# A change to a kernel

A Trainium2 kernel in raw Bass. Each change is traced through the code before it is run; then its result is given, and at the end why.

## The inputs

From the reference program:

~~~python
D_MODEL = 2048
BATCH = 1
SEQ = 256
DEPTH = 1
DEC_BATCH = 8
DEC_SEQ = 4
PAST_LEN = 256
PAGE_SIZE = 128
N_HEADS = 16
HEAD_DIM = 64
D_ATTN = N_HEADS * HEAD_DIM
D_CONV = 1024
CONV_W = 3
D_FF = ((8 * D_MODEL // 3 + 255) // 256) * 256
Q_BLOCK = 128
RMS_EPS = 1e-6
ATTN_SCALE = HEAD_DIM ** -0.5
FORGET_BIAS_INIT = 4.0
IN_SIZES = (D_ATTN, D_ATTN, D_ATTN, N_HEADS, D_CONV, D_CONV, D_CONV, D_MODEL, D_MODEL)
N_IN = sum(IN_SIZES)
kernel_name = "fox_shortconv_gated_hybrid_step"
_drawn_inputs = setup_inputs
def setup_inputs(seed: int = 0) -> dict:
    key = jax.random.key(seed)
    ks = jax.random.split(key, 24)
    n_pages = PAST_LEN // PAGE_SIZE
    n_pool = (DEC_BATCH * n_pages * 5) // 4
    nrm = lambda k, shape, s=1.0: jax.random.normal(k, shape, jnp.float32) * s
    page_table = jax.random.permutation(ks[0], n_pool)[:DEC_BATCH * n_pages]
    page_table = page_table.reshape(DEC_BATCH, n_pages).astype(jnp.int32)
    return {
        "x_prompt": nrm(ks[1], (BATCH, SEQ, D_MODEL)),
        "x_sample": nrm(ks[2], (DEC_BATCH, DEC_SEQ, D_MODEL)),
        "cache_k": nrm(ks[3], (DEPTH, n_pool, PAGE_SIZE, N_HEADS, HEAD_DIM)),
        "cache_v": nrm(ks[4], (DEPTH, n_pool, PAGE_SIZE, N_HEADS, HEAD_DIM)),
        "cache_logf": jax.nn.log_sigmoid(FORGET_BIAS_INIT + nrm(ks[5], (DEPTH, n_pool, PAGE_SIZE, N_HEADS), 0.5)),
        "state_conv": nrm(ks[6], (DEPTH, DEC_BATCH, CONV_W - 1, D_CONV)),
        "page_table": page_table,
        "c_prompt": nrm(ks[7], (BATCH, D_MODEL)),
        "c_sample": nrm(ks[8], (DEC_BATCH, D_MODEL)),
        "w_ada": nrm(ks[9], (DEPTH, D_MODEL, 6 * D_MODEL), 0.5 * D_MODEL ** -0.5),
        "b_ada": nrm(ks[10], (DEPTH, 6 * D_MODEL), 0.02),
        "g_pre1": 1.0 + nrm(ks[11], (DEPTH, D_MODEL), 0.02),
        "w_in": nrm(ks[12], (DEPTH, D_MODEL, N_IN), D_MODEL ** -0.5),
        "b_f": FORGET_BIAS_INIT + nrm(ks[13], (DEPTH, N_HEADS), 0.5),
        "w_conv": nrm(ks[14], (DEPTH, CONV_W, D_CONV), CONV_W ** -0.5),
        "w_oa": nrm(ks[15], (DEPTH, D_ATTN, D_MODEL), D_ATTN ** -0.5),
        "w_ob": nrm(ks[16], (DEPTH, D_CONV, D_MODEL), D_CONV ** -0.5),
        "w_o": nrm(ks[17], (DEPTH, D_MODEL, D_MODEL), D_MODEL ** -0.5),
        "g_post1": 1.0 + nrm(ks[18], (DEPTH, D_MODEL), 0.02),
        "g_pre2": 1.0 + nrm(ks[19], (DEPTH, D_MODEL), 0.02),
        "w_ffn_in": nrm(ks[20], (DEPTH, D_MODEL, 2 * D_FF), D_MODEL ** -0.5),
        "w_ffn_out": nrm(ks[21], (DEPTH, D_FF, D_MODEL), D_FF ** -0.5),
        "g_post2": 1.0 + nrm(ks[22], (DEPTH, D_MODEL), 0.02),
    }
def setup_inputs(seed=0):
    import zlib
    import numpy as np
    out = dict(_drawn_inputs(seed))
    spreads = {}
    factors = {'cache_logf': 8.0, 'g_post1': 8.0, 'g_pre2': 23.221, 'g_post2': 33.091}
    for name, (base, spread) in spreads.items():
        noise = np.random.default_rng([zlib.crc32(name.encode()), seed]).standard_normal(out[name].shape)
        drawn = base * np.exp(spread * noise) if base else spread * noise
        out[name] = __import__('jax').numpy.asarray(drawn.astype(out[name].dtype))
    for name, factor in factors.items():
        out[name] = (out[name] * factor).astype(out[name].dtype)
    return out
~~~

## The kernel

This version passes the check below. Parts that the changes do not touch are left out, as marked.

~~~python
from contextlib import ExitStack, contextmanager
import numpy as np
import concourse.bass as bass
import concourse.mybir as mybir
from concourse.alu_op_type import AluOpType as ALU
F32 = mybir.dt.float32
F32R = mybir.dt.float32r
I32 = mybir.dt.int32
ACT = mybir.ActivationFunctionType
AX = mybir.AxisListType
P = 128
EPS = 1e-6
MASKED = -1e30
RAW = 4
SPLIT = 2
SK = 4
SN = 512
MT = SN // P
class Own:
    def __init__(self, eng, sem):
        self.eng, self.sem, self.n, self.turn = eng, sem, 0, 0
    def mark(self, ins):
        ins.then_inc(self.sem, 1)
        self.n += 1
# ... lines 25 to 27 left out
    def wait(self, n=None):
# ... lines 29 to 38 left out
def layer(nc, x_prompt, x_sample, cache_k, cache_v, cache_logf, state_conv, page_table, c_prompt,
# ... lines 40 to 42 left out
    _, TP, D = x_prompt.shape
    SB, ST, _ = x_sample.shape
    TS = SB * ST
    NT = TP + TS
    _, POOL, PAGE, H, DH = cache_k.shape
# ... lines 48 to 51 left out
    DFF = w_ffn_out.shape[1]
    KT = D // P
# ... lines 54 to 56 left out
    NC = 1 + SB
    NMOD = 6
    SCALE = DH ** -0.5
    PAST = NPG * PAGE
    assert PAGE == P and NPG == 2 and DH == 64 and TP == 2 * P and CW == 3 and KT == 16
    assert KA == 8 and KC == 8 and NT <= 512 and KF == 11 * SK and SB == 8 and ST == 4
    CQ, CK, CV = 0, DA, 2 * DA
    CF = 3 * DA
    CU = CF + H
    CB, CC = CU + DC, CU + 2 * DC
    CGA = CU + 3 * DC
# ... lines 68 to 75 stand in the diff
    N_O = N_MIX + MIXES * PER_MIX
    PER_O = KT // SK
    N_F1 = N_O + MIXES * PER_O
    F1S = DFF // SN
    PER_F1 = 2 * KT // SK
# ... lines 81 to 87 stand in the diff
    G_QKV = G_B1 + 1
    G_MIX = G_QKV + 3 * HALVES
    G_O = G_MIX + 4 * MIXES
# ... lines 91 to 93 left out
    BT = KT - MT
    R_PAGES = N_MIX // RAW
    PAGE_TURNS = SB // 2
    R_MIX = R_PAGES + NPG * PAGE_TURNS
# ... lines 98 to 105 stand in the diff
    A_QKV = A_B1 + 1
    ADA_MAIN = A_QKV + len(ADA_AT)
    O_ADA = 3
# ... lines 109 to 115 stand in the diff
    Q_X1 = Q_O + KT
    Q_F = Q_X1 + PIECES
    M_O = 0
# ... lines 119 to 124 left out
    ROW_BANK = (4, 5, 4, 5, 6, 7, 6, 7, 2, 3, 7, 2)
    KEYS = PAST + TS
    CT = KA // 2
    ctx = ExitStack()
    with ctx:
        def sem(name):
            return ctx.enter_context(nc.semaphore(name))
# ... lines 132 to 146 left out
        mods = place("mods", [P, NMOD * KT, NC])
        modA = place("modA", [P, KT, NC])
        modG = place("modG", [P, KT, NC])
        cT = place("cT", [P, KT, 32])
# ... lines 151 to 160 left out
        ada_sb = place("ada_sb", [P, SN])
        rstd = place("rstd", [P, NT])
        lfc = place("lfc", [P, SB, NPG, H], where=at[0] - -(-4 * NT // 32) * 32)
        raw = [place(f"raw{s}", [P, SK, SN]) for s in range(RAW)]
        off_split = at[0]
        w_hi, w_lo = zip(*[(place(f"w_hi{s}", [P, SK, SN], F32R), place(f"w_lo{s}", [P, SK, SN], F32R))
                           for s in range(SPLIT)])
        xT = place("xT", [P, KT, NT])
        off_act = at[0]
        a_hi = place("a_hi", [P, KT, NT], F32R)
        a_lo = place("a_lo", [P, KT, NT], F32R)
        R = at[0]
# ... lines 173 to 175 left out
        ada = [place(f"ada{s}", [P, SK, SN], where=R + s * SK * SN * 4) for s in range(RAW)]
# ... lines 177 to 192 left out
        xn = [place(f"xn{j}", [P, SK, NT], where=o_qkv + j * SK * NT * 4) for j in range(2)]
# ... lines 194 to 196 left out
        u_t = place("u_t", [P, MT, NT], where=o); o += MT * NT * 4
        conv = place("conv", [P, MT, NT], where=o); o += MT * NT * 4
        acc_C = place("acc_C", [P, MT, NT], where=o - MT * NT * 4)
        acc_B = place("acc_B", [P, MT, NT], where=tail)
        acc_u1 = place("acc_u1", [P, MT, NT], where=o_qkv + 3 * B_ACT8)
        acc_C1 = place("acc_C1", [P, MT, NT], where=o_qkv + 3 * B_ACT8 + MT * NT * 4)
        acc_half = (u_t, acc_C, acc_B, acc_u1, acc_C1)
# ... lines 204 to 218 left out
        after = place("after", [P, P], where=R + 3 * DA * 4 + TP * 4)
# ... lines 220 to 258 left out
        bank = [ctx.enter_context(nc.psum_tensor(f"bank{b}", [P, 512], F32)) for b in range(8)]
        s_c, s_rows, s_bf, s_x, s_wf, s_table, s_lfc = (sem(n) for n in (
            "c_in", "rows_in", "bf_in", "x_in", "wf_in", "table_in", "lfc_in"))
        raw_full = [sem(f"raw_full{s}") for s in range(RAW)]
        ada_full = [sem(f"ada_full{s}") for s in range(RAW)]
        ada_t_full = [sem(f"ada_t_full{s}") for s in range(RAW)]
        s_out, s_kout = sem("out_done"), sem("kout_done")
        raw_turn, mm_turn, ada_turn, bank_turn = (sem(n) for n in (
            "raw_turn", "mm_turn", "ada_turn", "bank_turn"))
        hi_done = sem("hi_done")
        act_hi, act_lo = sem("act_hi"), sem("act_lo")
        consts, c_sigm, c_silu, cT_ps, cT_ready = (sem(n) for n in (
            "consts", "c_sigm", "c_silu", "cT_ps", "cT_ready"))
        rows_ps, vec_ready, x_ps = sem("rows_ps"), sem("vec_ready"), sem("x_ps")
        ada_copied, ada_T, ada_mods = (sem(n) for n in ("ada_copied", "ada_T", "ada_mods"))
        sq_done, sqr_done, ms_ps, ms_done, root_done, x1_done, x1A_done, f_done = (sem(n) for n in (
# ... lines 275 to 281 stand in the diff
        wf_hi_done, wf_split = sem("wf_hi_done"), sem("wf_split")
        s_zout = sem("zout_done")
        fixed, cleared, pool_sel, sums_ready = (sem(n) for n in ("fixed", "cleared", "pool_sel", "sums_ready"))
        z_ready, z_ps, z_out = sem("z_ready"), sem("z_ps"), sem("z_out")
        z_made, y_made = sem("z_made"), sem("y_made")
        rowT_ps, rowT_a, rowT_d, suf_ps, suf_done, sufT_ps, sufT_done = (sem(n) for n in (
            "rowT_ps", "rowT_a", "rowT_d", "suf_ps", "suf_done", "sufT_ps", "sufT_done"))
        S_ps, S_max, S_exp, S_norm, PT_ps, PT_out, O_ps, O_hi, O_lo = (
            sem(n) for n in ("S_ps", "S_max", "S_exp", "S_norm", "PT_ps", "PT_out", "O_ps", "O_hi", "O_lo"))
        sK_ps, sK_a, sK_d, sK_new, sQ, sS_ps, sS_max, sS_exp, sS_norm, sP_ps, sP_out, sO_sb, sOT, sO_hi, sO_lo = (
            sem(n) for n in ("sK_ps", "sK_a", "sK_d", "sK_new", "sQ", "sS_ps", "sS_max", "sS_exp", "sS_norm",
                             "sP_ps", "sP_out", "sO_sb", "sOT", "sO_hi", "sO_lo"))
        page_used = sem("page_used")
        y_ps, y_out, y_out_d, s_yout = sem("y_ps"), sem("y_out"), sem("y_out_d"), sem("yout_done")
        own_act, own_dve, own_pool, own_sp = sem("own_act"), sem("own_dve"), sem("own_pool"), sem("own_sp")
        def slots(w):
# ... lines 298 to 305 stand in the diff
            if name == "k":
                return k_rows[0:min(P, NT - b * P), b, at_]
            return v_rows[half][:, b, :] if b < 2 else v_new[:, at_]
        def copy_row(eng, copy, n):
            dst = row_tile(n)
            eng.wait_ge(rowT_ps, n + 1)
            copy(dst, bank[ROW_BANK[n]][0:dst.shape[0], :]).then_inc((rowT_a, rowT_d)[n % 2], 1)
        def sample_out(e):
            rows = slice(DH * e, DH * e + DH)
            src = bank[6][rows, :].rearrange("p (r c x) -> p c r x", r=2, x=32)
# ... lines 316 to 320 left out
        def _(sp):
            def load_ada(m, s, src, ring=ada):
                sp.wait_ge(ada_turn, m + 1)
                sp.dma_start(ring[s][:, :, :], src).then_inc(ada_full[s], 16)
# ... lines 325 to 369 stand in the diff
                         for pg in range(NPG)]
                for kv, src in enumerate((cache_k, cache_v)):
                    slot = 2 * (s % 2) + kv
                    if s < 2:
                        sp.wait_ge(raw_turn, N_MIX + slot + 1)
                    elif kv == 0:
                        sp.wait_ge(sK_ps, 4 * (s - 1))
# ... lines 377 to 382 left out
            with sp.Fori(0, MIXES) as i:
                for t in range(PER_MIX):
# ... lines 385 to 388 left out
                    if t < 4:
                        src = wv_in[t, :, :, bass.ds(CGA + i * SN, SN)]
                    elif t < 6:
                        src = wv_oa[t - 4, :, :, bass.ds(i * SN, SN)]
                    elif t < 10:
                        src = wv_in[t - 6, :, :, bass.ds(CGB + i * SN, SN)]
                    else:
                        src = wv_ob[t - 10, :, :, bass.ds(i * SN, SN)]
                    if t in (4, 10):
                        sp.wait_ge(raw_turn, N_MIX + PER_MIX * i + t + 1)
                        sp.sem_inc(own_sp, 1)
                        sp.dma_start(raw[t % RAW][:, :, :], src).then_inc(raw_full[t % RAW], 16)
                    else:
                        load_w(N_MIX + PER_MIX * i + t, t % RAW, src)
            def load_o(i):
                for t in range(PER_O):
# ... lines 405 to 411 stand in the diff
                sp.wait_ge(m_done, MIXES + 1)
                load_group(ADA_MAIN + i, ada_o)
            load_o(O_ADA)
# ... lines 415 to 421 stand in the diff
                load_t(q)
            def load_f1(i, ga=None, first=False):
                for t in range(PER_F1):
                    col = (t // 4) * DFF + i * SN
                    load_w(N_F1 + PER_F1 * i + t, t % RAW, wv_f1[t % 4, :, :, bass.ds(col, SN)])
                    if first and t == 3:
                        for q in range(2, SK):
                            sp.wait_ge(ada_turn, SK * (ADA_T + 1) + q + 1)
# ... lines 430 to 441 left out
            for c in range(4):
                sp.wait_ge(y_out, 3 * c + 3 if c < 3 else 11)
                if c == 3:
                    sp.wait_ge(y_out_d, 1)
                cols = slice(SN * c, SN * c + SN)
                sp.dma_start(y_prompt[0].rearrange("(b p) n -> p b n", p=P)[:, :, cols], y_rows[:, 0:2, cols]).then_inc(s_yout, 16)
                sp.dma_start(y_sample.rearrange("s t n -> (s t) n")[:, cols], y_rows[0:TS, 2, cols]).then_inc(s_yout, 16)
# ... lines 449 to 455 stand in the diff
                        ada_transpose(between)
                    if inside is not None:
                        inside(mt)
# ... lines 459 to 481 stand in the diff
            pe.sem_inc(ada_turn, RAW)
            pe.sem_inc(ada_T, 1)
            def keep_warm(times, out=bank[6]):
                for _ in range(times):
                    pe.matmul(out[:, 0:TP], ones[:, 0:P], ones[:, 0:TP], start=True, stop=True)
# ... lines 487 to 489 left out
            for kt in range(KT):
                mm = pe.transpose(bank[6][:, NC * kt:NC * (kt + 1)], c_rows[:, kt * P:kt * P + P], ident[0:NC, 0:NC])
            mm.then_inc(cT_ps, 1)
            def turn_rows_in():
# ... lines 494 to 497 left out
                for kt in range(KC):
                    mm = pe.transpose(bank[5][:, 2 * P + 2 * SB * kt:2 * P + 2 * SB * (kt + 1)],
                                      st_rows[:, kt * P:kt * P + P], ident[0:2 * SB, 0:2 * SB])
                mm.then_inc(rows_ps, 1)
            def turn_x(kt):
                pe.wait_ge(s_x, 48)
                if kt >= 4:
                    pe.wait_ge(bank_turn, kt - 4 + 1)
                for b in range(3):
                    rows = min(P, NT - b * P)
                    mm = pe.transpose(bank[kt % 4][:, b * P:b * P + rows], x_rows[0:rows, b, kt * P:kt * P + P],
                                      ident[0:rows, 0:rows])
                mm.then_inc(x_ps, 1)
            def ada_group(g, ring=ada, late=0):
# ... lines 512 to 539 stand in the diff
                mm = pe.matmul(bank[7][:, b * P:b * P + rows], ones[0:rows, 0:P], diag[0:rows, b, 0:rows],
                               start=True, stop=True)
# ... lines 542 to 567 stand in the diff
                    ada_group(g, ring, late)
                if t == 3:
                    ada_transpose(g)
            for t in range(SK):
                product(N_B1 + t, t == 0, t == 3, G_B1, SK * t, a_hi, a_lo, t % SPLIT)
                ada_beside(A_B1, t, ada)
            pe.wait_ge(wf_split, 1)
            acc = bank[6][0:H, 0:NT]
            for kt in range(KT):
                pe.matmul(acc, wf_hi[:, kt, :], a_lo[:, kt, :], start=kt == 0, stop=False)
                pe.matmul(acc, wf_hi[:, kt, :], a_hi[:, kt, :], start=False, stop=False)
                mm = pe.matmul(acc, wf_lo[:, kt, :], a_hi[:, kt, :], start=False, stop=kt == KT - 1)
            mm.then_inc(f_ps, 1)
            def turn_z():
                pe.wait_ge(z_ready, 1)
                pe.wait_ge(f_z, 1)
                for kt in range(KC):
                    mm = pe.transpose(bank[6 + kt // 4][0:2 + 2 * SB, (kt % 4) * P:(kt % 4) * P + P],
                                      z_end[:, kt, :], ident[:, :])
                mm.then_inc(z_ps, 1)
            def turn_lf():
                pe.wait_ge(f_lf, 1)
                pe.wait_ge(z_out, 1)
                for b in range(3):
                    rows = min(P, NT - b * P)
                    mm = pe.transpose(bank[6][0:rows, H * b:H * b + H], lf[:, b * P:b * P + rows], ident[0:H, 0:H])
# ... lines 594 to 902 left out
        def _(act):
            own = Own(act, own_act)
            act.sem_inc(ada_copied, 1)
            def split_hi(n, s, use, buf):
                act.wait_ge(raw_full[s], 16 * use)
                act.wait_ge(mm_turn, MT * n + MT)
                nc.scalar.copy(w_hi[buf][:, :, :], raw[s][:, :, :]).then_inc(hi_done, 1)
# ... lines 910 to 921 left out
            nc.scalar.activation(c_sig[:, :, :], bank[6][:, 0:KT * NC].rearrange("p (k r) -> p k r", k=KT),
                                 ACT.Sigmoid).then_inc(c_sigm, 1)
# ... lines 924 to 939 stand in the diff
                    nc.scalar.copy(a_hi[:, k0 + a0:k0 + a0 + PIECE, TP:NT], xn[c % 2][:, a0:a0 + PIECE, TP:NT]
                                   ).then_inc(act_hi, 1)
# ... lines 942 to 953 left out
            def inverse_root(n, sums):
                act.wait_ge(ms_ps, sums)
                nc.scalar.activation(rstd[:, :], bank[7][:, 0:NT], ACT.Ln, scale=1.0 / D).then_inc(ms_done, 1)
# ... lines 957 to 999 stand in the diff
                if t == 2:
                    act.wait_ge(s_wf, 16)
                    nc.scalar.copy(wf_hi[:, :, :], wf[:, :, :]).then_inc(wf_hi_done, 1)
                if t == 3:
                    copy_ada(A_B1)
            split_round(ROUNDS + SK)
# ... lines 1006 to 1014 left out
            def evict(u, mt):
                n, t = N_QKV + u, u % PER_HALF
                dst = (qT, kT, vT)[t // 4][:, 4 * (u // PER_HALF) + mt, :]
# ... lines 1018 to 1282 left out
        def _(dve):
            own = Own(dve, own_dve)
            tt, ts, stt = nc.vector.tensor_tensor, nc.vector.tensor_scalar, nc.vector.scalar_tensor_tensor
            def split_lo(n, s, buf):
                dve.wait_ge(hi_done, n + 1)
                tt(w_lo[buf][:, :, :], raw[s][:, :, :], w_hi[buf][:, :, :].bitcast(F32),
                   ALU.subtract).then_inc(raw_turn, 1)
            def groups_done(n, mt):
                dve.wait_ge(mm_turn, MT * SPLIT + MT * n + mt + 1)
            def seqs(ap, kts):
                return ap.rearrange("p k (s t) -> p k s t", s=SB)
            def cond(tile, k0, kts):
                return tile[:, k0:k0 + kts, 1:NC].unsqueeze(3).broadcast_to([P, kts, SB, ST])
# ... lines 1296 to 1324 left out
            def first_root():
# ... lines 1326 to 1336 left out
                for b in range(3):
                    ins = ts(diag[:, b, :], ident[:, :], small[:, 6 + b:7 + b], None, ALU.mult)
                ins.then_inc(diag_done, 1)
            def first_rstd():
                dve.wait_ge(diag_ps, 1)
                nc.vector.tensor_copy(rstd[:, :], bank[7][:, 0:NT]).then_inc(rstd_ready, 1)
                dve.wait_ge(rstd_ready, 1)
            def inverse_root(n, sums):
                dve.wait_ge(ms_ps, sums)
                dve.wait_ge(ms_done, n)
                own.mark(ts(sq4[:, 1, :], bank[7][:, 0:NT], -0.5 / D, None, ALU.mult))
# ... lines 1348 to 1353 stand in the diff
                own.mark(tt(mods[:, lo_:hi_, :], mods[:, lo_:hi_, :],
                            bT[:, lo_:hi_].unsqueeze(2).broadcast_to([P, hi_ - lo_, NC]), ALU.add))
                own.wait()
            def scaled(dst, g0, part, plus, k0=0, k1=KT):
                own.mark(stt(dst[:, k0:k1, :], mods[:, part * KT + k0:part * KT + k1, :], plus,
                             vecT[:, g0 + k0:g0 + k1].unsqueeze(2).broadcast_to([P, k1 - k0, NC]), ALU.add, ALU.mult))
                own.wait()
            def split_act_lo(n, src, kt, hi, lo, kd):
# ... lines 1362 to 1406 stand in the diff
            for kt in range(KT):
# ... lines 1408 to 1448 stand in the diff
                                           st_T[:, :, :, :]))
            def make_z(half, u, C, n):
                dve.wait_ge(bank_turn, BT + MT * (G_UCB + n + 2))
                own.wait()
                for mt in range(MT):
                    kt = MT * half + mt
                    own.mark(tt(z_p[:, kt, CW - 1:CW - 1 + TP], C[:, mt, 0:TP], u[:, mt, 0:TP], ALU.mult))
                    own.mark(tt(z_s[:, kt, :, CW - 1:CW - 1 + ST], C[:, mt, TP:NT].rearrange("p (s t) -> p s t", s=SB),
                                u[:, mt, TP:NT].rearrange("p (s t) -> p s t", s=SB), ALU.mult))
                own.wait()
            def conv_taps(kt, mt, wc):
# ... lines 1460 to 1466 left out
                own.mark(ts(c_s, zs0, wc(0), None, ALU.mult))
                for tap in (1, 2):
                    zp, zs = z_at(tap)
                    own.wait()
                    own.mark(stt(c_p, zp, wc(tap), c_p, ALU.mult, ALU.add))
                    own.mark(stt(c_s, zs, wc(tap), c_s, ALU.mult, ALU.add))
# ... lines 1473 to 1503 stand in the diff
            add_ada(A_B1, A_B1)
            dve.wait_ge(s_bf, 16)
            dve.wait_ge(f_ps, 1)
            own.mark(ts(lfz[:, :], bank[6][0:H, 0:NT], bf[:, 0:1], None, ALU.add))
# ... lines 1508 to 1517 left out
            def copy_lf():
                dve.wait_ge(lfr_ps, 1)
                for b in range(3):
                    rows = min(P, NT - b * P)
                    ins = nc.vector.tensor_copy(lfr[0:rows, b, :], bank[6][0:rows, H * b:H * b + H])
# ... lines 1523 to 1918 left out
def kernel(**inputs):
# ... lines 1920 to 1927 left out
    B, T, D = arrays["in_x_prompt"].shape
    SB, ST, _ = arrays["in_x_sample"].shape
    L, _, _, H, DH = arrays["in_cache_k"].shape
    _, _, CP, DC = arrays["in_state_conv"].shape
# ... lines 1932 to 1938 left out
~~~

## The check

Each version is built for the chip and then run in the instruction-level simulator with its race detector on. The run must end, and the outputs must be finite and agree with the reference within bounds. A version can fail by a data race, a semaphore race, a deadlock, NaN or inf, wrong values, a read of memory that it has not written, or a refusal by the build. The simulator fills memory that was never written with NaN and refuses most reads of bytes that still belong to an earlier tile. The race detector takes semaphore waits and drains, with what follows from them, as order. Queue order serves between TensorE's matmuls and transposes, except in the row-tile case below; on another engine it does not order a compute instruction's write after an earlier compute instruction's read, whatever the distance. It also counts as data races, when nothing orders them, two engines on one PSUM bank and 32-partition quadrant, reads included; two matmuls from different row tiles of one tiling mode into one bank and quadrant; and two Pool instructions in which different Q7 cores both read or both write the same 16 partitions, the cores being counted from each operand's start partition. A wait on an engine's compute instruction covers its earlier compute instructions. Most reads of SBUF or PSUM bytes last written under another tensor's name are refused, padding included.

## Change 1, to the kernel above

~~~diff
--- before.py
+++ after.py
@@ -68,8 +68,10 @@
     CGB = CGA + D
     HALVES = DC // SN
     PER_HALF = 3 * KT // SK
+    HALF = SK // 2
+    EARLY = 4
     N_UCB = 0
-    N_QKV = N_UCB + HALVES * PER_HALF
+    N_QKV = N_UCB + EARLY + HALVES * PER_HALF
     N_MIX = N_QKV + HALVES * PER_HALF
     MIXES = D // SN
     PER_MIX = 2 * (KT // SK) + 2 * (KA // SK)
@@ -81,7 +83,7 @@
     N_F2 = N_F1 + F1S * PER_F1
     PER_F2 = 2 * (KF // SK)
     CUT = 5
-    ROUNDS = CUT * (KT // SK)
+    ROUNDS = EARLY + CUT * (KT // SK)
     N_B1 = N_UCB + ROUNDS
     G_UCB = 0
     G_B1 = G_UCB + ROUNDS
@@ -98,8 +100,9 @@
     R_O = R_MIX + MIXES * PER_MIX // RAW
     R_F1 = R_O + MIXES * PER_O // RAW
     R_F2 = R_F1 + F1S * PER_F1 // RAW
-    ADA_G = NMOD * D // SN
-    ADA_FIRST = 2 * D // SN
+    SPARE = 2
+    ADA_G = NMOD * D // SN + SPARE
+    ADA_FIRST = 2 * D // SN + SPARE
     ADA_AT = (0, 2, 5, 7, 10, 12, 15, 17)
     QKV = HALVES * PER_HALF
     A_B1 = ADA_FIRST
@@ -109,7 +112,7 @@
     ADA_T = ADA_MAIN + O_ADA
     ADA_F = ADA_T + 2
     F_ADA = ADA_G - ADA_F
-    assert ADA_FIRST == 2 * SK and F_ADA == 2 and ADA_T * SN == 5 * D
+    assert ADA_FIRST == 2 * SK + SPARE and F_ADA == 2 and (ADA_T - SPARE) * SN == 5 * D
     PIECE = 2
     PIECES = KT // PIECE
     Q_O = 0
@@ -275,7 +278,7 @@
             "sq_done", "sqr_done", "ms_ps", "ms_done", "root_done", "x1_done", "x1A_done", "f_done"))
         rstd_ready, eps_done = sem("rstd_ready"), sem("eps_done")
         sumsq_done, diag_done, diag_ps = sem("sumsq_done"), sem("diag_done"), sem("diag_ps")
-        x_upd = sem("x_upd")
+        x_upd, x_early, early_lo = sem("x_upd"), sem("x_early"), sem("early_lo")
         gate_done, m_done = sem("gate_done"), sem("m_done")
         f_ps, f_z, f_ln, f_lf, lfr_ps, lfr_done, cum_ps, cum_done = (sem(n) for n in (
             "f_ps", "f_z", "f_ln", "f_lf", "lfr_ps", "lfr_done", "cum_ps", "cum_done"))
@@ -298,8 +301,13 @@
             return w[0].rearrange("(q a p) n -> q p a n", a=SK, p=P)
         wv_ada, wv_in, wv_oa, wv_ob, wv_o, wv_f1, wv_f2 = map(
             slots, (w_ada, w_in, w_oa, w_ob, w_o, w_ffn_in, w_ffn_out))
+        wv_early = w_in[0, 0:SK * P, :].rearrange("(h a p) n -> h p a n", a=HALF, p=P)
         half_cols = {"q": CQ, "k": CK, "v": CV}
         round_cols = (CU, CC, CB, CU + SN, CC + SN)
+        def round_of(n):
+            if n < 2 * EARLY:
+                return n % EARLY, HALF * (n // EARLY), HALF
+            return (n - EARLY) % CUT, SK * ((n - EARLY) // CUT), SK
         def row_tile(n):
             name, half, b = ROWS[n]
             at_ = slice(512 * half, 512 * half + 512)
@@ -325,45 +333,61 @@
             def load_w(n, s, src):
                 sp.wait_ge(raw_turn, n + 1)
                 sp.dma_start(raw[s][:, :, :], src).then_inc(raw_full[s], 16)
-            def load_first(g):
-                col = (1 - g % 2) * D + (g // 2) * SN
-                for q in range(SK):
-                    load_ada(SK * g + q, q, wv_ada[q, :, :, col:col + SN])
+            def load_first(v):
+                if v < 2 * SPARE:
+                    col = (1 - v % 2) * D + v // 2 * (SN // 2)
+                    for q in range(SK):
+                        sp.wait_ge(ada_turn, SK * v + q + 1)
+                        sp.dma_start(ada[q][:, :, 0:SN // 2],
+                                     wv_ada[q, :, :, col:col + SN // 2]).then_inc(ada_full[q], 16)
+                else:
+                    col = (1 - v % 2) * D + (v - SPARE) // 2 * SN
+                    for q in range(SK):
+                        load_ada(SK * v + q, q, wv_ada[q, :, :, col:col + SN])
             def load_rounds(n0, n1):
                 for n in range(n0, n1):
-                    col = round_cols[n % CUT]
-                    load_w(N_UCB + n, n % RAW, wv_in[n // CUT, :, :, col:col + SN])
+                    c, k0, kn = round_of(n)
+                    cols = slice(round_cols[c], round_cols[c] + SN)
+                    if kn == SK:
+                        load_w(N_UCB + n, n % RAW, wv_in[k0 // SK, :, :, cols])
+                    else:
+                        sp.wait_ge(raw_turn, N_UCB + n + 1)
+                        sp.dma_start(raw[n % RAW][:, 0:kn, :],
+                                     wv_early[k0 // kn, :, :, cols]).then_inc(raw_full[n % RAW], 16)
             for b in range(2):
                 sp.dma_start(x_rows[:, b, :], x_prompt[0, b * P:b * P + P, :]).then_inc(s_x, 16)
             sp.dma_start(x_rows[0:TS, 2, :], x_sample.rearrange("s t n -> (s t) n")).then_inc(s_x, 16)
             load_first(0)
             load_rounds(0, 1)
             load_first(1)
-            load_rounds(1, 3)
+            load_rounds(1, 4)
             load_first(2)
-            load_rounds(3, 6)
             load_first(3)
-            load_rounds(6, 9)
+            load_rounds(4, 9)
             load_first(4)
-            load_rounds(9, 11)
+            load_rounds(9, 10)
             load_first(5)
-            load_rounds(11, 13)
+            load_rounds(10, 13)
             load_first(6)
             load_rounds(13, 15)
             load_first(7)
-            load_rounds(15, ROUNDS)
+            load_rounds(15, 17)
+            load_first(8)
+            load_rounds(17, 19)
+            load_first(9)
+            load_rounds(19, ROUNDS)
             for t in range(SK):
                 load_w(N_B1 + t, t % RAW, wv_in[t, :, :, CB + SN:CB + 2 * SN])
                 if t == 2:
                     for q in range(SK):
-                        load_ada(SK * A_B1 + q, q, wv_ada[q, :, :, A_B1 * SN:A_B1 * SN + SN])
+                        load_ada(SK * A_B1 + q, q, wv_ada[q, :, :, (A_B1 - SPARE) * SN:(A_B1 - SPARE + 1) * SN])
             for u in range(QKV):
                 col = half_cols["qkv"[u % PER_HALF // 4]] + u // PER_HALF * SN
                 load_w(N_QKV + u, u % RAW, wv_in[u % 4, :, :, col:col + SN])
                 if u - 1 in ADA_AT:
                     ga = A_QKV + ADA_AT.index(u - 1)
                     for q in range(SK):
-                        load_ada(SK * ga + q, q, wv_ada[q, :, :, ga * SN:ga * SN + SN])
+                        load_ada(SK * ga + q, q, wv_ada[q, :, :, (ga - SPARE) * SN:(ga - SPARE + 1) * SN])
             sp.wait_ge(s_table, 16)
             for s in range(SB):
                 pages = [sp.value_load(table[0:1, s * NPG + pg:s * NPG + pg + 1], min_val=0, max_val=POOL - 1)
@@ -405,7 +429,7 @@
                     load_w(N_O + PER_O * i + t, t, wv_o[t, :, :, bass.ds(i * SN, SN)])
             def load_group(ga, ring):
                 for q in range(SK):
-                    load_ada(SK * ga + q, q, wv_ada[q, :, :, bass.ds(ga * SN, SN)], ring)
+                    load_ada(SK * ga + q, q, wv_ada[q, :, :, bass.ds((ga - SPARE) * SN, SN)], ring)
             with sp.Fori(0, O_ADA) as i:
                 load_o(i)
                 sp.wait_ge(mm_turn, MT * (SPLIT + N_O))
@@ -415,7 +439,7 @@
             load_group(ADA_T, ada_o)
             def load_t(q):
                 sp.dma_start(ada_t[q][:, :, :],
-                             wv_ada[q, :, :, (ADA_T + 1) * SN:(ADA_T + 2) * SN]).then_inc(ada_t_full[q], 16)
+                             wv_ada[q, :, :, (ADA_T + 1 - SPARE) * SN:(ADA_T + 2 - SPARE) * SN]).then_inc(ada_t_full[q], 16)
             sp.wait_ge(act_hi, H_HI + 2 + 4)
             sp.wait_ge(act_lo, 6 + 4)
             for q in range(2):
@@ -449,7 +473,7 @@
             sp.wait_ge(s_yout, 16 * 8)
         @block.tensor
         def _(pe):
-            def product(n, first, last, G, kt0, hi, lo, buf, between=None, inside=None):
+            def product(n, first, last, G, kt0, hi, lo, buf, between=None, inside=None, tiles=SK):
                 pe.wait_ge(raw_turn, RAW + n + 1)
                 for mt in range(MT):
                     if mt == 2 and between is not None:
@@ -459,23 +483,24 @@
                     if first:
                         pe.wait_ge(bank_turn, BT + MT * G + mt + 1)
                     cols = slice(mt * P, mt * P + P)
-                    for a in range(SK):
+                    for a in range(tiles):
                         acc, kt = bank[mt][:, 0:NT], kt0 + a
                         pe.matmul(acc, w_hi[buf][:, a, cols], lo[:, kt, :], start=first and a == 0, stop=False)
                         pe.matmul(acc, w_hi[buf][:, a, cols], hi[:, kt, :], start=False, stop=False)
                         mm = pe.matmul(acc, w_lo[buf][:, a, cols], hi[:, kt, :], start=False,
-                                       stop=last and a == SK - 1)
+                                       stop=last and a == tiles - 1)
                     mm.then_inc(mm_turn, 1)
-            def ada_slot(q, use, ring=ada, full=ada_full):
+            def ada_slot(q, use, ring=ada, full=ada_full, cols=SN):
                 pe.wait_ge(full[q], 16 * use)
                 for a in range(SK):
-                    mm = pe.matmul(bank[4][32 * a:32 * a + 32, :], cT[:, SK * q + a, :], ring[q % len(ring)][:, a, :],
+                    mm = pe.matmul(bank[4][32 * a:32 * a + 32, 0:cols], cT[:, SK * q + a, :],
+                                   ring[q % len(ring)][:, a, 0:cols],
                                    start=q == 0, stop=q == SK - 1, tile_position=(0, 32 * a))
                 mm.then_inc(ada_turn, 1)
-            def ada_transpose(g):
+            def ada_transpose(g, tiles=MT):
                 pe.wait_ge(ada_copied, g + 2)
                 pe.wait_ge(ada_mods, g + 1)
-                for m in range(MT):
+                for m in range(tiles):
                     mm = pe.transpose(bank[5][:, m * P:m * P + P], ada_sb[:, m * P:m * P + P], ident[:, :])
                 mm.then_inc(ada_T, 1)
             pe.sem_inc(mm_turn, MT * SPLIT)
@@ -512,28 +537,32 @@
                 pe.wait_ge(ada_copied, g + 1)
                 for q in range(SK):
                     ada_slot(q, g + 1 - late, ring)
-            def round_product(n, between=None):
-                q = n // CUT
-                pe.wait_ge(act_lo, q + 1)
-                product(N_UCB + n, True, True, G_UCB + n, SK * q, a_hi, a_lo, n % SPLIT, between)
+            def round_product(n, between=None, inside=None):
+                c, k0, kn = round_of(n)
+                if n < EARLY:
+                    pe.wait_ge(early_lo, 1)
+                else:
+                    pe.wait_ge(act_lo, k0 // SK + 1)
+                product(N_UCB + n, True, True, G_UCB + n, k0, a_hi, a_lo, n % SPLIT, between, inside, kn)
+            def early_slot(q, v):
+                ada_slot(q, v + 1, cols=SN // 2)
             pe.wait_ge(cT_ready, 1)
             pe.wait_ge(ada_copied, 1)
             keep_warm(4)
             for kt in range(KT // 2):
                 turn_x(kt)
-            ada_slot(0, 1)
+            early_slot(0, 0)
             for kt in range(KT // 2, KT // 2 + 4):
                 turn_x(kt)
-            ada_slot(1, 1)
+            early_slot(1, 0)
             for kt in range(KT // 2 + 4, KT):
                 turn_x(kt)
             turn_rows_in()
-            ada_slot(2, 1)
+            early_slot(2, 0)
+            early_slot(3, 0)
             keep_warm(2)
-            ada_slot(3, 1)
-            keep_warm(1)
             pe.wait_ge(vec_ready, 1)
-            ada_transpose(0)
+            ada_transpose(0, HALF)
             pe.wait_ge(diag_done, 1)
             for b in range(3):
                 rows = min(P, NT - b * P)
@@ -542,26 +571,42 @@
             mm.then_inc(diag_ps, 1)
             pe.wait_ge(ada_copied, 2)
             for q in range(SK):
-                ada_slot(q, 2)
-                keep_warm(2 if q < SK - 1 else 1)
-            ada_transpose(1)
+                early_slot(q, 1)
+                keep_warm(1)
+            ada_transpose(1, HALF)
             keep_warm(6)
             round_product(0)
             round_product(1)
-            ada_group(2)
-            round_product(2, 2)
-            round_product(3)
-            ada_group(3)
-            round_product(4, 3)
+            pe.wait_ge(ada_copied, 3)
+            for q in range(SK):
+                early_slot(q, 2)
+            def fourth_visit(mt):
+                if mt == 3:
+                    ada_transpose(2, HALF)
+                    pe.wait_ge(ada_copied, 4)
+                    for q in range(SK):
+                        early_slot(q, 3)
+            round_product(2, None, fourth_visit)
+            def its_transposes(mt):
+                if mt == 1:
+                    ada_transpose(3, HALF)
+            round_product(3, None, its_transposes)
+            for n in range(EARLY, 2 * EARLY):
+                round_product(n)
+            ada_group(4)
+            round_product(2 * EARLY, 4)
+            ada_group(5)
+            ada_transpose(5)
             for c in (1, 2):
-                round_product(CUT * c)
-                ada_group(2 * c + 2)
-                round_product(CUT * c + 1, 2 * c + 2)
-                round_product(CUT * c + 2)
-                ada_group(2 * c + 3)
-                round_product(CUT * c + 3, 2 * c + 3)
-                round_product(CUT * c + 4)
-            for n in range(3 * CUT, ROUNDS):
+                n = EARLY + CUT * c
+                round_product(n)
+                ada_group(2 * c + 4)
+                round_product(n + 1, 2 * c + 4)
+                round_product(n + 2)
+                ada_group(2 * c + 5)
+                round_product(n + 3, 2 * c + 5)
+                round_product(n + 4)
+            for n in range(EARLY + 3 * CUT, ROUNDS):
                 round_product(n)
             def ada_beside(g, t, ring, late=0):
                 if t == 1:
@@ -924,16 +969,19 @@
             act.dma_start(bf[:, :], b_f[0].rearrange("(h a) -> h a", a=1)).then_inc(s_bf, 16)
             act.dma_start(table[0:1, :], page_table.rearrange("(a s) g -> a (s g)", a=1)).then_inc(s_table, 16)
             nc.scalar.preload_act_table_set("natural_log_exp_and_others")
-            def copy_ada(g):
+            def copy_ada(g, cols=SN):
                 act.wait_ge(ada_turn, RAW + SK * g + SK)
                 act.wait_ge(ada_T, g + 1)
-                nc.scalar.copy(ada_sb[:, :], bank[4][:, :]).then_inc(ada_copied, 1)
+                nc.scalar.copy(ada_sb[:, 0:cols], bank[4][:, 0:cols]).then_inc(ada_copied, 1)
             def split_act(src, kt, dst, kd, tiles=SK):
                 nc.scalar.copy(dst[:, kd:kd + tiles, :], src[:, bass.ds(kt, tiles), :]).then_inc(act_hi, 1)
-            def split_h(c):
+            def split_h(c, h=None):
                 k0 = SK * c
-                act.wait_ge(x_upd, c + 1)
-                for a0 in range(0, SK, PIECE):
+                if h == 0:
+                    act.wait_ge(x_early, 1)
+                else:
+                    act.wait_ge(x_upd, c + 1)
+                for a0 in range(0, SK, PIECE) if h is None else (PIECE * h,):
                     for a in range(a0, a0 + PIECE):
                         nc.scalar.activation(a_hi[:, k0 + a, 0:TP], xn[c % 2][:, a, 0:TP], ACT.Identity,
                                              bias=mods[:, k0 + a, 0:1])
@@ -957,43 +1005,55 @@
                 act.wait_ge(ms_done, n)
                 nc.scalar.activation(rstd[:, :], rstd[:, :], ACT.Exp, scale=-0.5).then_inc(root_done, 1)
             def split_round(n):
-                split_hi(N_UCB + n, n % RAW, n // RAW + 1, n % SPLIT)
-            def first_round(n, m0=0, m1=MT):
-                for mt in range(m0, m1):
+                if n >= 2 * EARLY:
+                    split_hi(N_UCB + n, n % RAW, n // RAW + 1, n % SPLIT)
+                    return
+                act.wait_ge(raw_full[n % RAW], 16 * (n // RAW + 1))
+                act.wait_ge(mm_turn, MT * (N_UCB + n) + MT)
+                nc.scalar.copy(w_hi[n % SPLIT][:, 0:HALF, :], raw[n % RAW][:, 0:HALF, :]).then_inc(hi_done, 1)
+            def first_round(n):
+                if n == 2 * EARLY:
+                    act.wait_ge(bank_turn, BT + MT * (G_UCB + n + 1))
+                for mt in range(MT):
                     groups_done(N_UCB + n, mt)
-                    nc.scalar.copy(acc_half[n][:, mt, :], bank[mt][:, 0:NT]).then_inc(bank_turn, 1)
+                    nc.scalar.copy(acc_half[round_of(n)[0]][:, mt, :], bank[mt][:, 0:NT]).then_inc(bank_turn, 1)
             first_root()
-            copy_ada(0)
+            copy_ada(0, SN // 2)
             act.wait_ge(x_ps, KT)
             split_round(0)
-            copy_ada(1)
-            split_h(0)
+            copy_ada(1, SN // 2)
+            split_h(0, 0)
             split_round(1)
             first_round(0)
             split_round(2)
+            copy_ada(2, SN // 2)
             first_round(1)
-            copy_ada(2)
             split_round(3)
+            copy_ada(3, SN // 2)
             first_round(2)
+            split_h(0, 1)
             split_round(4)
             first_round(3)
-            copy_ada(3)
-            split_round(5)
-            first_round(4, 0, 2)
+            for n in range(5, 2 * EARLY + 1):
+                split_round(n)
+            copy_ada(4)
+            split_round(2 * EARLY + 1)
+            first_round(2 * EARLY)
+            copy_ada(5)
             split_h(1)
-            first_round(4, 2)
-            split_round(6)
+            split_round(2 * EARLY + 2)
             for c in (1, 2):
-                copy_ada(2 * c + 2)
-                split_round(CUT * c + 2)
-                split_round(CUT * c + 3)
-                copy_ada(2 * c + 3)
-                split_round(CUT * c + 4)
+                n = EARLY + CUT * c
+                copy_ada(2 * c + 4)
+                split_round(n + 2)
+                split_round(n + 3)
+                copy_ada(2 * c + 5)
+                split_round(n + 4)
                 split_h(c + 1)
-                split_round(CUT * c + 5)
-                split_round(CUT * c + 6)
+                split_round(n + 5)
+                split_round(n + 6)
             act.dma_start(wf[:, :, :], w_in[0, :, CF:CF + H].rearrange("(k p) n -> p k n", p=P)).then_inc(s_wf, 16)
-            for n in range(3 * CUT + 2, ROUNDS):
+            for n in range(EARLY + 3 * CUT + 2, ROUNDS):
                 split_round(n)
             for t in range(SK):
                 split_round(ROUNDS + t)
@@ -1348,6 +1408,7 @@
                 refine_root(n)
             def add_ada(n, g):
                 dve.wait_ge(ada_T, n + 2)
+                g = g - SPARE
                 src = bank[5][:, :].rearrange("p (m j r) -> p m r j", m=MT, j=4)[:, :, 0:NC, :]
                 nc.vector.tensor_reduce(mods[:, bass.ds(MT * g, MT), :], src, AX.X, ALU.add).then_inc(ada_mods, 1)
             def add_bias(lo_, hi_):
@@ -1362,45 +1423,60 @@
                 dve.wait_ge(act_hi, n + 1)
                 tt(lo[:, kd:kd + SK, :], src[:, bass.ds(kt, SK), :], hi[:, kd:kd + SK, :].bitcast(F32),
                    ALU.subtract).then_inc(act_lo, 1)
-            def prepare_scale(c):
-                k0 = SK * c
-                dve.wait_ge(ada_mods, 2 * c + 2)
-                add_bias(KT + k0, KT + k0 + SK)
-                scaled(modA, 0, 1, 1.0, k0, k0 + SK)
-                for a in range(SK):
-                    own.mark(stt(xn[c % 2][:, a, 0:TP], xT[:, k0 + a, 0:TP], modA[:, k0 + a, 0:1], rstd[:, 0:TP],
-                                 ALU.mult, ALU.mult))
-                v = xn[c % 2][:, :, TP:NT]
-                own.mark(tt(v, xT[:, k0:k0 + SK, TP:NT], rstd[:, TP:NT].unsqueeze(1).broadcast_to([P, SK, TS]),
+            def prepare_scale(visit, c, a0=0, a1=SK):
+                k0, k1 = SK * c + a0, SK * c + a1
+                dve.wait_ge(ada_mods, visit + 2)
+                add_bias(KT + k0, KT + k1)
+                scaled(modA, 0, 1, 1.0, k0, k1)
+                for a in range(a0, a1):
+                    own.mark(stt(xn[c % 2][:, a, 0:TP], xT[:, SK * c + a, 0:TP], modA[:, SK * c + a, 0:1],
+                                 rstd[:, 0:TP], ALU.mult, ALU.mult))
+                v = xn[c % 2][:, a0:a1, TP:NT]
+                own.mark(tt(v, xT[:, k0:k1, TP:NT], rstd[:, TP:NT].unsqueeze(1).broadcast_to([P, a1 - a0, TS]),
                             ALU.mult))
                 own.wait()
-                v = seqs(v, SK)
-                own.mark(tt(v, v, cond(modA, k0, SK), ALU.mult))
-            def prepare_shift(c):
+                v = seqs(v, a1 - a0)
+                own.mark(tt(v, v, cond(modA, k0, a1 - a0), ALU.mult))
+            def prepare_shift(visit, c, a0=0, a1=SK):
+                k0, k1 = SK * c + a0, SK * c + a1
+                dve.wait_ge(ada_mods, visit + 2)
+                add_bias(k0, k1)
+                v = seqs(xn[c % 2][:, a0:a1, TP:NT], a1 - a0)
+                ins = tt(v, v, cond(mods, k0, a1 - a0), ALU.add)
+                if a1 < SK:
+                    ins.then_inc(x_early, 1)
+                    dve.wait_ge(x_early, 1)
+                else:
+                    ins.then_inc(x_upd, 1)
+                    dve.wait_ge(x_upd, c + 1)
+            def h_lo(c, h=None):
                 k0 = SK * c
-                dve.wait_ge(ada_mods, 2 * c + 3)
-                add_bias(k0, k0 + SK)
-                v = seqs(xn[c % 2][:, :, TP:NT], SK)
-                tt(v, v, cond(mods, k0, SK), ALU.add).then_inc(x_upd, 1)
-                dve.wait_ge(x_upd, c + 1)
-            def h_lo(c):
-                k0 = SK * c
-                for a0 in range(0, SK, PIECE):
+                for a0 in range(0, SK, PIECE) if h is None else (PIECE * h,):
                     dve.wait_ge(act_hi, (SK * c + a0) // PIECE + 1)
                     for a in range(a0, a0 + PIECE):
                         stt(a_lo[:, k0 + a, 0:TP], xn[c % 2][:, a, 0:TP], mods[:, k0 + a, 0:1],
                             a_hi[:, k0 + a, 0:TP].bitcast(F32), ALU.add, ALU.subtract)
                     ins = tt(a_lo[:, k0 + a0:k0 + a0 + PIECE, TP:NT], xn[c % 2][:, a0:a0 + PIECE, TP:NT],
                              a_hi[:, k0 + a0:k0 + a0 + PIECE, TP:NT].bitcast(F32), ALU.subtract)
-                ins.then_inc(act_lo, 1)
-            def add_first(n):
-                add_ada(n, n // 2 + SK * (1 - n % 2))
+                ins.then_inc(early_lo if h == 0 else act_lo, 1)
+            def add_first(v):
+                add_ada(v, SPARE + (v - SPARE) // 2 + SK * (1 - v % 2))
+            def add_early(v):
+                dve.wait_ge(ada_T, v + 2)
+                src = bank[5][:, 0:HALF * P].rearrange("p (m j r) -> p m r j", m=HALF, j=4)[:, :, 0:NC, :]
+                k0 = KT * (1 - v % 2) + v // 2 * HALF
+                nc.vector.tensor_reduce(mods[:, k0:k0 + HALF, :], src, AX.X, ALU.add).then_inc(ada_mods, 1)
             def split_round(n):
-                split_lo(N_UCB + n, n % RAW, n % SPLIT)
+                if n >= 2 * EARLY:
+                    split_lo(N_UCB + n, n % RAW, n % SPLIT)
+                    return
+                dve.wait_ge(hi_done, N_UCB + n + 1)
+                tt(w_lo[n % SPLIT][:, 0:HALF, :], raw[n % RAW][:, 0:HALF, :],
+                   w_hi[n % SPLIT][:, 0:HALF, :].bitcast(F32), ALU.subtract).then_inc(raw_turn, 1)
             def later_round(n):
-                dst = acc_half[n % CUT]
-                if n == CUT:
-                    dve.wait_ge(bank_turn, BT + MT * (G_UCB + CUT + 1))
+                dst = acc_half[round_of(n)[0]]
+                if n in (EARLY, 2 * EARLY + 1):
+                    dve.wait_ge(bank_turn, BT + MT * (G_UCB + n + 1))
                 for mt in range(MT):
                     groups_done(N_UCB + n, mt)
                     tt(dst[:, mt, :], bank[mt][:, 0:NT], dst[:, mt, :], ALU.add).then_inc(bank_turn, 1)
@@ -1408,41 +1484,52 @@
                 copy_x(kt)
             first_root()
             copy_rows_in()
-            add_first(0)
+            add_early(0)
             first_rstd()
-            prepare_scale(0)
+            prepare_scale(0, 0, 0, HALF)
             split_round(0)
-            add_first(1)
-            prepare_shift(0)
-            h_lo(0)
+            add_early(1)
+            prepare_shift(1, 0, 0, HALF)
+            h_lo(0, 0)
             split_round(1)
             split_round(2)
+            add_early(2)
+            prepare_scale(2, 0, HALF, SK)
             split_round(3)
-            add_first(2)
-            prepare_scale(1)
-            split_round(4)
-            split_round(5)
-            add_first(3)
-            prepare_shift(1)
+            add_early(3)
+            prepare_shift(3, 0, HALF, SK)
+            h_lo(0, 1)
+            for n in range(EARLY, 2 * EARLY):
+                split_round(n)
+                if n > EARLY:
+                    later_round(n - 1)
+            split_round(2 * EARLY)
+            later_round(2 * EARLY - 1)
+            add_first(4)
+            prepare_scale(4, 1)
+            split_round(2 * EARLY + 1)
+            add_first(5)
+            prepare_shift(5, 1)
             h_lo(1)
-            split_round(6)
-            later_round(5)
+            split_round(2 * EARLY + 2)
+            later_round(2 * EARLY + 1)
             for c in (1, 2):
-                split_round(CUT * c + 2)
-                later_round(CUT * c + 1)
-                add_first(2 * c + 2)
-                split_round(CUT * c + 3)
-                prepare_scale(c + 1)
-                later_round(CUT * c + 2)
-                split_round(CUT * c + 4)
-                add_first(2 * c + 3)
-                prepare_shift(c + 1)
-                later_round(CUT * c + 3)
+                n = EARLY + CUT * c
+                split_round(n + 2)
+                later_round(n + 1)
+                add_first(2 * c + 4)
+                split_round(n + 3)
+                prepare_scale(2 * c + 4, c + 1)
+                later_round(n + 2)
+                split_round(n + 4)
+                add_first(2 * c + 5)
+                prepare_shift(2 * c + 5, c + 1)
+                later_round(n + 3)
                 h_lo(c + 1)
-                split_round(CUT * c + 5)
-                later_round(CUT * c + 4)
-                split_round(CUT * c + 6)
-                later_round(CUT * c + 5)
+                split_round(n + 5)
+                later_round(n + 4)
+                split_round(n + 6)
+                later_round(n + 5)
             dve.wait_ge(act_lo, 4)
             own.mark(nc.vector.memset(z_p[:, :, 0:CW - 1], 0.0))
             own.mark(nc.vector.tensor_copy(z_s[:, :, :, 0:CW - 1],
@@ -1473,31 +1560,32 @@
             def conv_tile(half, mt):
                 kt = MT * half + mt
                 conv_taps(bass.ds(kt, 1), mt, lambda tap: vecT[:, 4 * KT + tap * KC + kt:4 * KT + tap * KC + kt + 1])
-            split_round(17)
-            later_round(16)
-            split_round(18)
-            make_z(0, u_t, acc_C, 16)
-            later_round(17)
-            split_round(19)
-            later_round(18)
-            split_round(20)
-            later_round(19)
-            make_z(1, acc_u1, acc_C1, 19)
+            n = EARLY + 3 * CUT
+            split_round(n + 2)
+            later_round(n + 1)
+            split_round(n + 3)
+            make_z(0, u_t, acc_C, n + 1)
+            later_round(n + 2)
+            split_round(n + 4)
+            later_round(n + 3)
+            split_round(n + 5)
+            later_round(n + 4)
+            make_z(1, acc_u1, acc_C1, n + 4)
             dve.sem_inc(z_made, 1)
-            split_round(21)
+            split_round(n + 6)
             conv_tile(0, 0)
             conv_tile(0, 1)
-            split_round(22)
+            split_round(n + 7)
             conv_tile(0, 2)
             conv_tile(0, 3)
             own.wait()
-            split_round(23)
+            split_round(n + 8)
             for mt in range(MT):
                 own.mark(tt(yT[:, mt, :], acc_B[:, mt, :], conv[:, mt, :], ALU.mult))
             own.wait()
             dve.wait_ge(wf_hi_done, 1)
             tt(wf_lo[:, :, :], wf[:, :, :], wf_hi[:, :, :].bitcast(F32), ALU.subtract).then_inc(wf_split, 1)
-            split_round(24)
+            split_round(n + 9)
             own.mark(nc.vector.tensor_copy(z_end[:, :, 0:2], z_p[:, :, TP:TP + 2]))
             nc.vector.tensor_copy(z_end[:, :, 2:2 + 2 * SB].rearrange("p k (s t) -> p k s t", s=SB),
                                   z_s[:, :, :, ST:ST + 2]).then_inc(z_ready, 1)
~~~

### Trace

1. Hunks in order.
 - Constants: `EARLY = 4`, `HALF = 2`, `ROUNDS = EARLY + 20`, `N_QKV` +4. `SPARE = 2` shifts `ADA_G` and `ADA_FIRST`.
 - Semaphores: `x_early` and `early_lo` are added.
 - `wv_early` and `round_of` are added.
 - SP: `load_first` has half-width visits 0 to 3, `load_rounds` has half-depth rounds 0 to 7, the load order is new, and ada column indices become `ga - SPARE`.
 - PE: `product` gains `tiles`, `ada_slot` gains `cols`, `ada_transpose` gains `tiles`. The first rounds are reordered on banks 0-5.
 - ACT: `copy_ada` gains `cols`, `split_h` gains `h`, with half `split_round` and `first_round`.
 - DVE: `prepare_scale`, `prepare_shift`, `h_lo`, `add_early`, `later_round`, and the tail renumbered.

2. Numbering. `ROUNDS`=24, `N_B1`=24, and `N_QKV`=0+4+24=28=24+SK. `N_MIX`=52, so `R_PAGES`=13 exactly. 28 and 52 keep the parities mod RAW and mod SPLIT. `ADA_FIRST`=10, `A_QKV`=11, `ADA_MAIN`=19, `ADA_T`=22, `ADA_F`=24, `ADA_G`=26. The assert asks 20*512=10240=5*2048 and F_ADA=2; both hold.

3. Does every (column, k) pair occur once? n=0..3 give columns 0..3 with kt 0,1. n=4..7 give the same columns with kt 2,3. n=8 gives column 4 with k0=0 and four tiles. n=9 gives (0, 4, 4), n=14 (0, 8, 4), n=23 (4, 12, 4). `wv_early[k0 // kn]` picks rows 0-255, then 256-511. Coverage is complete.

4. Ada columns. Visits 0,1,2,3 load D+0, 0, D+256, 256, each 256 wide. `add_early` writes mods 16-17, 0-1, 18-19, 2-3. Visit 4 loads D+512; `add_first(4)` passes 2+1+4=7, less SPARE 5, so mods 20-23. Visit 9 loads column 1536 and passes 5, less SPARE 3, so mods 12-15. A_B1=10 loads column 4096 and writes mods 32-35. These agree.

5. Half-width operands: does anything read unwritten bytes? The PE writes bank 4 columns 0:256 on all four 32-partition strips, `ada_sb[:, 0:cols]` copies exactly those, and two transposes fill bank 5 columns 0:256. `src` in `add_early` is `bank[5][:, 0:HALF * P]`, with r=32 and 9 kept. No unwritten column is touched. The matmuls keep start at q=0; each strip is its own column tile in its own quadrant, and all rows are used, so there are no different row tiles.

6. Ada handshakes. `ada_copied` starts at 1, `ada_T` at 1, `ada_turn` at 4. `prepare_scale` waits `ada_mods` ≥ visit+2, which fits one initial increment plus one per visit. Visit 2's slots wait `ada_copied` 3, visit 3's wait 4, group 4 waits 5. `copy_ada(3)` waits `ada_turn` 20 and `ada_T` 4, met by `fourth_visit`, which transposes visit 2 before its slots. Each overwrite of banks 4 and 5 and of `ada_sb` follows its read.

7. Deadlock at rounds 0-3? PE round 0 needs `early_lo` 1: DVE `h_lo(0, 0)` needs `act_hi` 1, ACT `split_h(0, 0)` needs `x_early` 1, DVE `prepare_shift(1, ...)` needs `add_early(1)`, which needs `ada_T` 3 from `ada_transpose(1, HALF)` ahead of round 0. Round 2 stops at mt 3 for `ada_copied` 4; ACT's `copy_ada(2)` comes after `split_round(2)` and needs only slots and `ada_transpose(1, HALF)`, all of which the PE issued before round 2. Its `ada_mods` 3 is `add_early(1)`. Round 3 at mt 1 needs `ada_copied` 5 and `ada_mods` 4; bank 0 is freed by `first_round(2)`, ahead of `split_h(0, 1)`. DVE runs `add_early(2)` and `split_round(3)` before `add_early(3)`. No cycle.

8. Rounds 4-8. ACT `split_round(4)` waits `mm_turn` 20, products 0-2. `split_round(6)` waits 28, product 4, which needs `act_lo` 1, `raw_turn` 9 and `bank_turn` 29 upward. DVE has issued `h_lo(0, 1)` and `split_round(4)`; its `split_round(5)` needs only product 3, then `later_round(4)` frees the banks. At the end `split_round(8)` waits 36, product 6, which needs `later_round(5)`; already issued. `copy_ada(4)` waits `ada_turn` 24, after product 7, which needs `later_round(6)`, ahead of `split_round(8)` on DVE. It drains.

9. Can two engines' increments of `bank_turn` mix? Sixteen x turns, then ACT groups 0-3 reach 32; DVE round 4 waits 12+4*5=32. DVE groups 4-7 reach 48; ACT round 8 waits 12+4*9=48. ACT reaches 52; DVE round 9 waits 12+4*10=52. Each handover is ordered, and the same waits cover accumulators written by ACT and read by DVE. Round 9 adds into the column of round 4; product 9 waits 49 upward, so the older DVE write is covered.

10. SP order. Raw 4 waits `raw_turn` 5 after ada 3, which waits `ada_turn` 13-16, visit 2's slots, needing raw 0 and 1 only. Raw 8 waits split 4, and ada 4 follows it. Raw 9 waits split 5, and ada 5 waits group 4. Raws 10-12 wait splits 6-8. Ada 9 follows raw 18, which waits split 14, while group 9 comes after round 16. Raw 23 waits split 19. No load precedes one it depends on.

11. Does splitting chunk 0 race on `xn[0]`, `mods` or `a_hi`? ACT reads tiles 0,1 while DVE writes tiles 2,3; mods columns 0,1 against 2,3 and 18,19. `h_lo(0, 1)` waits `act_hi` 2 and chunk 1 waits 3, matching increments of one per piece. `x_upd` gains only one for chunk 0. In `prepare_shift` the read of `xn` follows the wait inside `add_bias`, covering the scale write. Per the Trainium skill's VectorE page the automatic DRAIN does not make a same-engine read-after-write safe; those waits stand.

12. Half weights: `w_hi[..][:, 0:HALF, :]` and `w_lo` are read for a=0,1 only; round 8 refills all four. Reuse waits `MT * n + MT`, so product n-2 is done before the overwrite, and DVE inherits this through `hi_done`.

13. Raw 3 is now loaded before ada 2, so the implied wait for visit 1's slots is gone. Is anything else on `raw3` then? Printed placements mark `off_split` and `off_act` after the raw ring, none on it; other placements are left out and cannot be settled. The raw 1 and 2 loads were already equally early.

14. Tail. The c=2 loop ends with split 20 and later 19; then n=19 gives split 21, later 20, `make_z` on 20 and 23. The latter waits 12+4*25=112=16+96. Splits end at 28=ROUNDS+SK-1+1: n+9=28 against a last index of 27?

15. Correcting step 14: the tail lists n+2..n+9, that is 21..28, and the old list was 17..24 with `ROUNDS`=20. The old B1 rounds were 20..23, and 24 was the first QKV round; ACT's `split_round(ROUNDS + SK)` matches it. The new 28 is N_QKV, so the counts agree.

16. Weighing. No printed line yields a race, a stall or a wrong index. The riskiest new access is ACT's round 8 copy with its `bank_turn` increments between DVE's, closed by `act.wait_ge(bank_turn, BT + MT * (G_UCB + n + 1))`. The remaining doubt is the earlier `raw3` load and left-out users of the shifted ada numbers. The forecast is a pass.

Verdict before the run: it passes the check (chance of passing: 84 in 100).

### Result

The version passed the check.

## Why change 1 passed

A near version failed with a semaphore race:

~~~text
SemaphoreRace: Activation (I-11119) increments semaphore 124:bank_turn from 48 to 49 and is not ordered after PE (I-1640)'s wait for it >= 46, which can be met by DVE (I-13014) (incremented it to 46) and also by this update: on hardware the wait may pass after either.
~~~

From that version to this one:

~~~diff
--- before.py
+++ after.py
@@ -1013,4 +1013,6 @@
                 nc.scalar.copy(w_hi[n % SPLIT][:, 0:HALF, :], raw[n % RAW][:, 0:HALF, :]).then_inc(hi_done, 1)
             def first_round(n):
+                if n == 2 * EARLY:
+                    act.wait_ge(bank_turn, BT + MT * (G_UCB + n + 1))
                 for mt in range(MT):
                     groups_done(N_UCB + n, mt)
~~~

The fragile place is `bank_turn`, whose increments now pass from ACT to DVE and back. ACT evicts rounds 0 to 3 (up to 32), DVE rounds 4 to 7 (33 to 48), ACT round 8 (49 to 52), then DVE again.

In the near version ACT's round 8 copy waited only for its product group. PE's round 8 group `mt` waits `BT + MT * G + mt + 1`: 45 for bank 0, 46 for bank 1. Value 45 comes from DVE's first increment of round 7. PE can then finish bank 0 and ACT can copy it and increment before DVE has read bank 1. That increment could serve as 46 and let PE overwrite bank 1. The message names exactly this: ACT's increment is not ordered after PE's wait for `>= 46`.

The added line makes ACT wait for 12 + 4*9 = 48, so all of round 7 has been evicted first. The rule is this: where, as here, a `>=` wait counts increments of 1, an increment that the wait did not count must be ordered after that wait or after the increments that the wait counted.

The handovers to DVE are closed by `if n in (EARLY, 2 * EARLY + 1):`, which waits for 32 and 52. In the kernel before the change ACT evicted rounds 0 to 4 and DVE all the later ones up to `ROUNDS`, so within these rounds only the wait at `n == CUT` was needed.

On a chip. No chip run of this version is shown, and a pass in the simulator leaves that open.

The trace in hindsight. The forecast was right. Step 9 decided it: it counted the handovers at 32, 48 and 52 and found a wait at each, and step 16 named the line that the near version lacks. Neither spelled out the threat itself, PE's wait for 46 being met by ACT's early increment. The numbering question raised in step 14 is answered in step 15: with `ROUNDS` at 24, index 28 is the first QKV round, as 24 was before. Step 13 rested partly on left-out placements around `raw3`; the simulator's pass settles that doubt for the check, as it does step 16's doubt about left-out users of the shifted ada numbers.

To carry over. When evictions counted on one shared semaphore move back to an engine that had handed them over, check that its first increment waits for the other engine's full count or is ordered after the waits that this count serves, since here the round's finished product group for bank 0 proves only that bank's earlier turn.
